# A change to a kernel

A Trainium2 kernel in raw Bass. Each change is traced through the code before it is run; then its result is given, and at the end why.

## The inputs

From the reference program:

~~~python
D_MODEL = 1024
BATCH = 1
SEQ = 256
DEPTH = 1
GDN_HEADS = 8
GDN_HEAD_DIM = 128
GDN_WIDTH = GDN_HEADS * GDN_HEAD_DIM
SSD_HEADS = 16
SSD_HEAD_DIM = 64
SSD_WIDTH = SSD_HEADS * SSD_HEAD_DIM
SSD_GROUPS = 2
SSD_STATE = 128
BC_WIDTH = SSD_GROUPS * SSD_STATE
MIX_WIDTH = GDN_WIDTH + SSD_WIDTH
CONV_K = 7
CHUNK = 64
N_EXPERTS = 16
EXPERT_FF = 512
EC_FACTOR = 2
EPS = 1e-6
DT_MIN = 1e-3
DT_MAX = 0.1
CONV_CH = 3 * GDN_WIDTH + SSD_WIDTH + 2 * BC_WIDTH
GATE_CH = GDN_WIDTH + SSD_WIDTH
SCALAR_CH = 4 * GDN_HEADS + 2 * SSD_HEADS
PROJ_OUT = CONV_CH + GATE_CH + SCALAR_CH
F32 = jnp.float32
DEPTH_2 = 2
BLOCK = 128
NEG = -1e30
MLA_HEADS = 8
MLA_Q_RANK = 256
MLA_KV_RANK = 128
MLA_NOPE = 64
MLA_ROPE = 32
MLA_V = 64
MLA_WIDTH = MLA_HEADS * MLA_V
ROPE_THETA = 10000.0
SWA_HEADS = 8
SWA_KV_HEADS = 2
SWA_GROUP = SWA_HEADS // SWA_KV_HEADS
SWA_HEAD_DIM = 64
SWA_WINDOW = 128
SWA_WIDTH = SWA_HEADS * SWA_HEAD_DIM
SWA_KV_WIDTH = SWA_KV_HEADS * SWA_HEAD_DIM
N_BRANCH = 3
def setup_inputs(seed=0):
    out = dict(first_inputs(seed))
    for name, value in second_inputs(seed + 1).items():
        if name != "x":
            out[name + "_2"] = value
    return out
def setup_inputs(seed=0):
    import zlib
    import numpy as np
    out = dict(_drawn_inputs(seed))
    spreads = {}
    factors = {'conv_b': 3.408,
     'gdn_norm_w': 4.728,
     'ssd_D': 5.606,
     'ssd_norm_w': 3.967,
     'norm2_w': 3.921,
     'b_ada_2': 2.773,
     'g_q_2': 8.0,
     'g_kv_2': 3.103,
     'sink_2': 28.578,
     'lam_k1_2': 8.0,
     'lam_k2_2': 19.842,
     'lam_q2_2': 2.817,
     'g_sub_2': 3.165}
    for name, (base, spread) in spreads.items():
        noise = np.random.default_rng([zlib.crc32(name.encode()), seed]).standard_normal(out[name].shape)
        drawn = base * np.exp(spread * noise) if base else spread * noise
        out[name] = __import__('jax').numpy.asarray(drawn.astype(out[name].dtype))
    for name, factor in factors.items():
        out[name] = (out[name] * factor).astype(out[name].dtype)
    return out
~~~

## The kernel

This version passes the check below. Parts that the changes do not touch are left out, as marked.

~~~python
import math
from contextlib import ExitStack
import concourse.bass as bass
from concourse import mybir
import numpy as np
P = 128
F32 = mybir.dt.float32
F32R = mybir.dt.float32r
ALU = mybir.AluOpType
ACT = mybir.ActivationFunctionType
AX_X = mybir.AxisListType.X
EPS = 1e-6
# ... lines 13 to 15 left out
DK = D // P
# ... lines 17 to 20 left out
CONV_CH = 3 * GH * GD + SH * SP_ + 2 * SG * P
CT = CONV_CH // P
GATE_CH = GH * GD + SH * SP_
# ... lines 24 to 48 left out
COLW = 512
# ... lines 50 to 57 left out
MODS = 3 * DK
V_GSUB = V_BADA + L2 * MODS
V_C = V_GSUB + L2
class Steps:
    def __init__(self, sem, names):
        self.sem, self.names, self.n = sem, names.split(), 0
    def at(self, name, r=0):
        return r * len(self.names) + self.names.index(name) + 1
    def one(self, name):
        due = self.names[self.n % len(self.names)]
        assert due == name, (due, name)
        self.n += 1
        return 1
# ... lines 71 to 79 left out
def constants_mixer():
    i = np.arange(P)
    row, col = i[:, None], i[None, :]
    eye = np.eye(P)
# ... lines 84 to 112 left out
def stream_plan():
    plan = [("w_in", 0, 0, DK, n * COLW, COLW) for n in range((CONV_CH + GATE_CH) // COLW)]
# ... lines 115 to 118 left out
    for g in range(NE // EG):
        for e in range(g * EG, (g + 1) * EG, 2):
            plan += [(w, (e, e + 1), k, DK // 2, 0, FF) for w, k in pair_order(e)]
        for e in range(g * EG, (g + 1) * EG, 2):
            plan += [("w_down", (e, e + 1), k, FF // P // 2, 0, D) for k in (0, FF // P // 2)]
    for l in range(L2):
        for b in range(3):
            section = [("w_in_2", l, 0, DK, c0, n) for c0, n in SECTIONS[b]]
            plan += section if b == 0 else section[1:]
            gate = [("w_in_2", l, 0, DK, GATES0 + b * D + c * COLW, COLW) for c in range(2)]
            latent = [("w_uq_2", l, 0, RQ // P, 0, HM * QK_M), ("w_ukv_2", l, 0, RKV // P, 0, HM * (NOPE + VM))]
            plan += gate[0:1] + latent + gate[1:] if b == 0 else gate
            if b < 2:
                plan.append(("w_in_2", l, 0, DK, *SECTIONS[b + 1][0]))
            plan.append((("w_o_mla_2", "w_o_swa_2", "w_o_diff_2")[b], l, 0, BRANCH // P, 0, D))
        plan += [("w_out_2", l, 0, DK, half * COLW, COLW) for half in range(2)]
    return plan
# ... lines 136 to 139 left out
def hybrid_kernel(nc, A, out, scratch):
    plan = stream_plan()
    parts_of = [(n, i, -(-k * w // HI)) for n, (name, _, _, k, _, w) in enumerate(plan) if name in SPLIT
                for i in range(-(-k * w // HI))]
    n1, n2 = (next(n for n, block in enumerate(plan) if block[0] == name) for name in ("w_gate", "w_in_2"))
    slot = [n % 2 if n < n1 else RING if n == n1 + 5 else (n - n1 + (2 if n < n1 + 5 else 1)) % RING if n < n2 else (n - n2) % (RING - 1) for n in range(len(plan))]
    slot = [{4: 0, 0: 4}.get(s, s) if n1 <= n < n2 else s for n, s in enumerate(slot)]
    ctx = ExitStack()
    with ctx:
        def sem(name):
            return ctx.enter_context(nc.semaphore(name))
# ... lines 151 to 156 left out
        bank = [ctx.enter_context(nc.psum_tensor(f"bank{i}", [P, 512], F32)) for i in range(8)]
# ... lines 158 to 167 left out
        cols = sb("cols", 4 * P)
        eye = sb("eye", P)
        small = sb("small", 64)
        ccol = sb("ccol", DK)
        modc = sb("modc", L2 * MODS)
        g_sub = sb("g_sub", L2)
        one32 = sb("one32", 1)
# ... lines 175 to 177 left out
        with ExitStack() as st:
# ... lines 179 to 201 left out
            ntmp = sb("ntmp", 2, 512, where=st)
# ... lines 203 to 205 left out
            with ExitStack() as s2:
                rows = sb("rows", 4, P, where=s2)
# ... lines 208 to 230 left out
            X, Y = ([four(free, 2048 + 1024 * i + 512 * s) for s in range(2)] for i in range(2))
# ... lines 232 to 251 left out
        with ExitStack() as st:
# ... lines 253 to 273 left out
            relb = small[:, 48:48 + HS + HD]
            same = small[:, 32:32 + NE]
# ... lines 276 to 314 left out
        gmask = {b: tri[:, 6 + 2 * i:8 + 2 * i, :] for i, b in enumerate(LEVELS)}
        own = tri[:, 6 + 2 * len(LEVELS), :]
        blocks, inverses = (nc.dram_tensor(n, (P, SQ * SQ), F32, kind="Internal").ap() for n in ("blocks", "inverses"))
# ... lines 318 to 330 left out
        def parts(block):
            name, i, k0, nk, c0, n = block
# ... lines 333 to 335 left out
        def arrived(n):
            return 16 * sum(len(parts(plan[m])) for m in range(n + 1) if slot[m] == slot[n])
        def block_free(n):
            if plan[n][0] in SPLIT:
                return hi_read, max(h for h, part in enumerate(parts_of) if part[0] == n) + 1
            return used, sum(block[0] not in SPLIT for block in plan[:n + 1])
# ... lines 342 to 344 left out
        for h, (n, i, m) in enumerate(parts_of):
            name, l, _, _, c0, w = plan[n]
# ... lines 347 to 355 left out
        def part_views(h):
            n, i, m = parts_of[h]
            nk, w = plan[n][3], plan[n][5]
# ... lines 359 to 363 left out
        front_pe = Steps(sem("front_pe"), "cols x0 x1 x2 x3 scal cs rows")
        front_act = Steps(sem("front_act"), "rms n0 n1 n2 n3 n4 n5 n6 n7 beta lnd eg ed")
        front_dve = Steps(sem("front_dve"), "cols xn0 xn1 g gc halves rows done")
# ... lines 367 to 375 left out
        gate_pe = Steps(sem("gate_pe"), "block")
        gate_act = Steps(sem("gate_act"), "block")
# ... lines 378 to 398 left out
        ssd_dx_pool = Steps(sem("ssd_dx_pool"), "chunk")
        ssdo_dve, ssdy_dve = Steps(sem("ssdo_dve"), "unit"), Steps(sem("ssdy_dve"), "state")
        ssdh_pe, ssdh_act = Steps(sem("ssdh_pe"), "cb"), Steps(sem("ssdh_act"), "cb")
# ... lines 402 to 413 stand in the diff
        mix_sums = Steps(sem("mix_sums"), "ssd")
        mixT_pe = Steps(sem("mixT_pe"), "bank")
# ... lines 416 to 419 left out
        wo_first, wo_hi, wo_lo, wo_read = Steps(sem("wo_first"), "piece"), Steps(sem("wo_hi"), "piece"), Steps(sem("wo_lo"), "piece"), sem("wo_read")
        n_out = next(n for n, block in enumerate(plan) if block[0] == "w_out")
# ... lines 422 to 427 stand in the diff
        N_MOE, N_ATT, N_BIAS = 1, 1 + 2 + 4, 2
        pre_pe = Steps(sem("pre_pe"), "table b0 b1 b2 b3 b4 b5 b6 b7 b8 b9 b10 b11 g0 g1 g2 g3")
# ... lines 430 to 432 left out
        rt_act = Steps(sem("rt_act"), "n0 n1 n2 squares exp hi0 hi1")
# ... lines 434 to 447 left out
        ln_act = Steps(sem("ln_act"), "n0 n1 n2 n3")
# ... lines 449 to 504 left out
        def tap(n, j):
            c = V_CW + j // V_CW_TILE * P + j % V_CW_TILE * CT + n
            return cols[:, c:c + 1]
        block = ctx.enter_context(nc.Block())
        @block.sync
        def _(sp):
            sp.dma_start(xres[:], A["x"][0].rearrange("(t p) d -> p t d", p=P)).then_inc(load_x, 16)
            sp.dma_start(eye[:], A["tri"][:, 0, :]).then_inc(load_eye, 16)
            for i, (name, at, lo, n) in enumerate(ROW_LOADS):
                sp.dma_start(rows[at % P:at % P + n, at // P, :], A[name + "_rows"][lo:lo + n, :]).then_inc(load_rows, 16)
            sp.dma_start(wscal[:], A["w_in"][0].rearrange("(k p) n -> p k n", p=P)[:, :, PROJ - SCAL:PROJ]
                         ).then_inc(load_small, 16)
            for dst, name in ((brow, "dtb"), (arow, "alog"), (drow, "ssd_D")):
                lo = 0
                for part in (A[name] if isinstance(A[name], list) else [A[name]]):
                    n = part.shape[-1]
                    sp.dma_start(dst[:, lo:lo + n], part.to_broadcast([P, n])).then_inc(load_small, 16)
                    lo += n
            for n, (name, _, _, nk, _, w) in enumerate(plan):
                if slot[n] in slot[:n]:
                    sp.wait_ge(*block_free(max(m for m in range(n) if slot[m] == slot[n])))
                if n == n1:
                    sp.wait_ge(mix_ssd.sem, 1)
                if n >= n1 and slot[n] == RING - 1 and RING - 1 not in slot[n1:n]:
                    sp.wait_ge(out_pe.sem, 4)
                for i, src in enumerate(parts(plan[n])):
                    dst = ring[slot[n]][:, i * nk * w:(i + 1) * nk * w]
# ... lines 532 to 537 stand in the diff
                    for i in range(2):
                        sp.dma_start(w_r[:, :, i * NE:(i + 1) * NE], A["w_router"][0].rearrange("(k p) e -> p k e", p=P)
                                     ).then_inc(load_router, 16)
                    sp.dma_start(slots[:], A["slots"]).then_inc(load_router, 16)
                    sp.dma_start(n2_rows[:], A["norm2_w"][0].rearrange("(p k) -> p k", p=P)).then_inc(load_router, 16)
            sp.wait_ge(cmb_dve.sem, cmb_dve.at("done1"))
            for i in range(4):
                t, half = i // 2, i % 2
                sp.wait_ge(x_done, i + 1)
                sp.dma_start(out[0, t * P:(t + 1) * P, half * COLW:(half + 1) * COLW], xres[:, t, half * COLW:(half + 1) * COLW]
                             ).then_inc(stored, 16)
            sp.wait_ge(stored, 4 * 16)
        @block.tensor
        def _(pe):
            taken = [0]
            def take(name):
                n = taken[0]
                taken[0] += 1
                got, _, _, nk, _, w = plan[n]
                assert got == name, (got, name)
                nk *= len(parts(plan[n]))
# ... lines 559 to 566 left out
            def take_split(name):
                n = taken[0]
                taken[0] += 1
                assert plan[n][0] == name and parts_of[part[0]][:2] == (n, 0), (plan[n], name)
# ... lines 571 to 581 left out
            def mm(o, lhsT, rhs, start=True, stop=True):
                return release(nc.tensor.matmul(o, lhsT, rhs, start=start, stop=stop))
# ... lines 584 to 587 left out
            def tr(o, i):
                return release(nc.tensor.transpose(o, i, eye[0:i.shape[0], 0:i.shape[0]]))
            pe.wait_ge(load_eye, 16)
            pe.wait_ge(load_rows, 16 * N_ROWS)
            for i, n in enumerate(ROWS_IN):
                last = tr(bank[7][:, i * P:i * P + n], rows[0:n, i, :])
            last.then_inc(front_pe.sem, front_pe.one("cols"))
# ... lines 595 to 618 left out
            def norm_pair(i):
                pe.wait_ge(norm_sq.sem, i + 1)
                if i == 0:
                    pe.wait_ge(front_dve.sem, front_dve.at("rows"))
# ... lines 623 to 627 left out
            for n in range(CONV_CH // COLW):
# ... lines 629 to 636 left out
                if n == 1:
                    pe.wait_ge(load_tri, 16)
                    pe.wait_ge(front_dve.sem, front_dve.at("g"))
                    for i, m in enumerate(("fw", "bw", "ones")):
                        last = mm(bank[5][:, i * 96:(i + 1) * 96], TRI[m], g[:].rearrange("p c n -> p (c n)"))
                    last.then_inc(front_pe.sem, front_pe.one("cs"))
                if n == 3:
# ... lines 644 to 646 left out
                    last.then_inc(front_pe.sem, front_pe.one("rows"))
# ... lines 648 to 724 left out
            def ada_rows(n, r):
                w = take("w_ada_2")
                if n == 0:
                    pe.wait_ge(c_ready, 2)
                if r and (n == ADA_LAST or n == ADA[r][0]):
                    for s in range(2):
                        pe.wait_ge(gdn_act[s].sem, gdn_act[s].at("Q2", r - 1))
                if n:
                    pe.wait_ge(ada_act.sem, n)
                for k in range(DK):
                    j = k % 4
# ... lines 736 to 748 stand in the diff
                for d in range(2):
                    b = bank[1 + u % 2 + 3 * d]
# ... lines 751 to 757 left out
            for r in range(GH // 2):
                n0, n1_, n2_ = ADA[r]
                ada_rows(n0, r)
                for s in range(2):
# ... lines 762 to 764 left out
                    if r:
                        pe.wait_ge(d_.sem, d_.at("o", r - 1))
# ... lines 767 to 773 stand in the diff
                    p_, d_, a_ = gdn_pe[s], gdn_dve[s], gdn_act[s]
                    pe.wait_ge(d_.sem, d_.at("G5", r))
                    for i in range(4):
                        last = mm(q4(B_[s], i), Yf[s][:, i, :], G[s][:, i, :])
                    last.then_inc(p_.sem, p_.one("X5"))
# ... lines 779 to 786 stand in the diff
                    p_, d_, a_ = gdn_pe[s], gdn_dve[s], gdn_act[s]
                    pe.wait_ge(a_.sem, a_.at("X5", r))
                    for i in range(4):
                        last = mm(q4(A_[s], i), LT[:, h, i, :], X[s][:, i, :])
                    last.then_inc(p_.sem, p_.one("P6"))
                for s in range(2):
                    p_, d_, a_ = gdn_pe[s], gdn_dve[s], gdn_act[s]
                    pe.wait_ge(d_.sem, d_.at("G6", r))
# ... lines 795 to 808 stand in the diff
                for s in range(2):
                    h = 2 * r + s
                    p_, d_, a_ = gdn_pe[s], gdn_dve[s], gdn_act[s]
                    pe.wait_ge(d_.sem, d_.at("us", r))
                    for i, (c, d) in enumerate(FIRST):
                        last = mm(q4(A_[s], i), knat[:, c, h * GD:(h + 1) * GD], LT[:, h, i, :])
                    last.then_inc(p_.sem, p_.one("S"))
                for s in range(2):
# ... lines 817 to 819 left out
                    for i, (c, d) in enumerate(SECOND):
                        last = mm(q4(B_[s], i), cT[:, KT0 + h, c * P:(c + 1) * P], LT[:, h, 2 + i, :])
                    last.then_inc(p_.sem, p_.one("K2"))
                    for i, (c, d) in enumerate(SECOND):
                        last = mm(q4(D_[s], i), cT[:, QT0 + h, c * P:(c + 1) * P], LT[:, h, 2 + i, :])
                    last.then_inc(p_.sem, p_.one("Q2"))
                for s in range(2):
# ... lines 827 to 829 left out
                    for i, (c, d) in enumerate(SECOND):
# ... lines 831 to 834 left out
                for s in range(2):
# ... lines 836 to 839 left out
                    for c, (f, w_) in enumerate(((0, 3), (2, 1))):
# ... lines 841 to 846 left out
            ada_rows(ADA_LAST, GH // 2)
            for gi in range(SG):
                for c in range(TT):
                    last = mm(q4(bank[0], 2 * gi + c), cT[:, BT0 + gi, c * P:(c + 1) * P], cT[:, CT0 + gi, c * P:(c + 1) * P])
# ... lines 851 to 857 stand in the diff
                    pe.wait_ge(mix_ssd.sem, 1)
                if i in (1, 2):
                    pe.wait_ge(ssd_exp.sem, 6 + i)
# ... lines 861 to 866 left out
            for u in range(8):
# ... lines 868 to 875 left out
                    pe.wait_ge(ssds_act.sem, v + 1)
                    mm(bank[3][:], cT[:, CT0 + v // 2, (1 - sd) * P:(2 - sd) * P], hst[v % 2]
                       ).then_inc(ssds_pe.sem, ssds_pe.one("y"))
# ... lines 879 to 887 stand in the diff
                for c in range(TT):
                    for j in range(2):
                        h = 2 * u + j
# ... lines 891 to 990 left out
            def modulation_gates():
                pe.wait_ge(pre_dve.sem, pre_dve.at("mod"))
                pe.wait_ge(sw_dve.sem, 2)
                for i in range(4):
# ... lines 995 to 999 left out
                    for j in range(4):
                        c = l * MODS + 2 * DK + 4 * half + j
                        last = mm(q4(bank[7 if i % 2 == 0 else 3], j), modc[:, c:c + 1].to_broadcast([P, P]), eye[:])
# ... lines 1003 to 1016 left out
            for gi in range(NE // EG):
                if gi:
                    pe.wait_ge(ex_dve.sem, ex_dve.at("h", gi - 1))
                for pair in range(2):
                    for i_block, (name, k0) in enumerate(pair_order(gi * EG + 2 * pair)):
# ... lines 1022 to 1074 left out
            def at(pair, *index):
                return [v[index] for v in pair]
# ... lines 1077 to 1111 left out
            def first_jobs(l, t, sections):
# ... lines 1113 to 1115 left out
                for ws, (kind, lo, n, _, _) in zip(sections, proj_jobs(0)[t]):
# ... lines 1117 to 1121 left out
                    for c in range(m):
                        if t == 0:
                            ws.append(next_part())
                        for k in range(DK):
                            if ws is sections[0] and c == 0 and k == DK // 2:
# ... lines 1127 to 1131 left out
                        elif ws is sections[1] and c == 0:
                            normed_transposes(l, 1)
                    last.then_inc(pj_pe.sem, pj_pe.one("job"))
            for l in range(L2):
# ... lines 1136 to 1140 left out
                for b in range(3):
# ... lines 1142 to 1145 left out
                    for section in proj_jobs(b)[1:] if b else []:
# ... lines 1147 to 1152 left out
                        elif m == 1:
                            w = next_part()
                            for kind, lo, n, t, _ in section:
                                o = job_bank()
                                for i in range(1 if kind == "T" else TT):
                                    for k in range(DK):
                                        if kind == "T":
# ... lines 1160 to 1214 left out
                            last.then_inc(tq_pe.sem, tq_pe.one("bank"))
# ... lines 1216 to 1288 left out
                        last.then_inc(ot_pe.sem, ot_pe.one("bank"))
# ... lines 1290 to 1306 left out
                        last.then_inc(ot_pe.sem, ot_pe.one("bank"))
# ... lines 1308 to 1333 left out
                        last.then_inc(yt_pe.sem, yt_pe.one("bank"))
# ... lines 1335 to 1352 left out
        @block.scalar
        def _(act):
# ... lines 1355 to 1361 left out
            def warm(fn):
                f(small[:, 20:21], one32[:], fn)
# ... lines 1364 to 1366 left out
            for t in range(TT):
                link(f(xn[:, t, :], xres[:, t, :], ACT.Square, accum_out=small[:, t:t + 1]))
            rms(small[:, 0:2], small[:, 2:4], D).then_inc(front_act.sem, front_act.one("rms"))
            act.wait_ge(front_dve.sem, front_dve.at("cols"))
            for k in range(DK):
                if k % 2 == 0:
                    act.wait_ge(front_pe.sem, front_pe.at(f"x{k // 2}"))
                f(xT[:, k, :], bank[k // 2][:, k % 2 * T:(k % 2 + 1) * T], ACT.Copy, scale=cols[:, V_N1 + k:V_N1 + k + 1]
                  ).then_inc(front_act.sem, front_act.one(f"n{k}"))
            f(ccol[:], cols[:, V_C:V_C + DK], ACT.Silu).then_inc(c_ready, 1)
# ... lines 1377 to 1408 left out
            for n in range(CT):
# ... lines 1410 to 1417 left out
                f(acc[:, i, :], raw[:, i, 0:T], ACT.Identity, scale=cols[:, V_CW + n:V_CW + n + 1],
                  bias=cols[:, V_CB + n:V_CB + n + 1]).then_inc(conv_tap0.sem, 1)
# ... lines 1420 to 1433 left out
            def gate_tile_out(n, t):
                act.wait_ge(gate_pe.sem, 2 * n + t + 1)
                f(gates[:, t, n * COLW:(n + 1) * COLW], bank[4 + 2 * (n % 2) + t][:], ACT.Silu).then_inc(gate_act.sem, 1)
# ... lines 1437 to 1439 left out
            def nat_copy(i):
                dst, t0, t, q = NAT[i]
                act.wait_ge(nat_pe.sem, i + 1)
                if dst is bnat:
# ... lines 1444 to 1474 left out
            def delta_squares(r):
                for s in range(2):
                    h = 2 * r + s
                    act.wait_ge(gdn_dve[s].sem, gdn_dve[s].at("o", r))
                    for t in range(TT):
                        last = f(cT[:, h, t * P:(t + 1) * P], onat[:, t, h * GD:(h + 1) * GD], ACT.Square,
                                 accum_out=small[:, 8 + t * GH + h:9 + t * GH + h])
                return last
            for r in range(GH // 2):
                if r:
                    delta_squares(r - 1)
                def each():
                    for s in range(2):
# ... lines 1488 to 1493 stand in the diff
                if n1_ is not None:
                    rows_out(n1_)
# ... lines 1496 to 1498 left out
                rows_out(n2_)
# ... lines 1500 to 1510 left out
                for s, h, p_, d_, a_, o_ in each():
                    act.wait_ge(p_.sem, p_.at("Q2", r))
                    for i, (c, d) in enumerate(((1, 0), (0, 1))):
# ... lines 1514 to 1531 left out
            f(cbs.rearrange("p g n -> p (g n)"), bank[0][:], ACT.Copy).then_inc(ssdh_act.sem, ssdh_act.one("cb"))
            ssd_exps(1)
            rows_out(ADA_LAST)
            state_copy(0)
            delta_squares(GH // 2 - 1).then_inc(mix_act.sem, mix_act.one("gdn"))
            def mix_copy(i):
# ... lines 1538 to 1541 left out
                if i < 4:
                    last = f(mixT_hi[0][:, 2 * i:2 * i + 2, :], b[:].rearrange("p (a n) -> p a n", a=2), ACT.Copy,
                             scale=cols[:, V_GDN:V_GDN + 1])
                else:
                    for j in range(2):
                        v = V_SSD + 2 * (i - 4) + j
                        last = f(mixT_hi[1][:, 2 * (i - 4) + j, :], b[:, j * T:(j + 1) * T], ACT.Copy, scale=cols[:, v:v + 1])
# ... lines 1549 to 1564 left out
            r_ = small[:, 24:24 + TT * SG]
# ... lines 1566 to 1574 left out
            def token_squares(q):
                half, t = q // 2, q % 2
                act.wait_ge(out_dve.sem, q + 1)
                return f(xn2[:, t, half * COLW:(half + 1) * COLW], xres[:, t, half * COLW:(half + 1) * COLW], ACT.Square,
                         scale=1.0 / math.sqrt(D), accum_out=small[:, q:q + 1])
            def token_copies(b):
                act.wait_ge(rt_pe.sem, rt_pe.at(f"x{b}"))
                for j in range(2):
                    k = 2 * b + j
                    last = f(xT[:, k, :], bank[b][:, j * T:(j + 1) * T], ACT.Copy, scale=cols[:, V_N2 + k:V_N2 + k + 1])
# ... lines 1585 to 1593 left out
            def high_part(t):
                f(xn2[:, t, :], xres[:, t, :], ACT.Copy, scale=small[:, 6 + t:7 + t])
                f(xn2_hi[:, t, :], xres[:, t, :], ACT.Copy, scale=small[:, 6 + t:7 + t]).then_inc(rt_act.sem, rt_act.one(f"hi{t}"))
            act.wait_ge(rt_dve.sem, rt_dve.at("max"))
            for t in range(TT):
                last = f(aff[:, t, :], aff[:, t, :], ACT.Exp, scale=small[:, 6 + t:7 + t], accum_out=stat[:, 2 + t:3 + t])
# ... lines 1600 to 1629 left out
            def combine_squares(t):
                act.wait_ge(cmb_dve.sem, cmb_dve.at(f"h{t}"))
                link(f(hid[:].rearrange("p a n -> p (a n)"), xres[:, t, :], ACT.Square, accum_out=small[:, 8 + t:9 + t]))
                rms(small[:, 8 + t:9 + t], small[:, 10 + t:11 + t], D).then_inc(cmb_act.sem, cmb_act.one(f"t{t}"))
# ... lines 1634 to 1639 left out
            def ln_squares(l, t):
# ... lines 1641 to 1644 left out
                link(f(hid[:].rearrange("p a n -> p (a n)") if l == t == 0 else xn3[:, t, :], xres[:, t, :], ACT.Square,
                       accum_out=small[:, t:t + 1]))
                rms(small[:, t:t + 1], small[:, 2 + t:3 + t], D).then_inc(ln_rms.sem, ln_rms.one(f"t{t}"))
            def ln_copies(l, t):
                for i in range(2):
                    act.wait_ge(ln_pe.sem, ln_pe.at(f"x{2 * t + i}", l))
                    for j in range(4):
                        k = 4 * i + j
                        last = f(xT[:, k, t * P:(t + 1) * P], bank[2 * t + i][:, j * P:(j + 1) * P], ACT.Identity,
                                 scale=s_col[:, l, k:k + 1], bias=modc[:, l * MODS + k:l * MODS + k + 1])
                    last.then_inc(ln_act.sem, ln_act.one(f"n{2 * t + i}"))
            def latent_squares(t):
                act.wait_ge(pj_act.sem, pj_act.n)
                for i, (lo, n) in enumerate(((0, RQ), (RQ, RKV))):
# ... lines 1659 to 1667 left out
            for l in range(L2):
                for b in range(3):
# ... lines 1670 to 1690 left out
                    if b == 0:
                        act.wait_ge(mp_pe.sem, mp_pe.at("c0", l))
                        for i in range(2):
                            v = V_GQ + 2 * l + i
                            last = f(cqT[:, i, :], bank[0][:, i * T:(i + 1) * T], ACT.Copy, scale=cols[:, v:v + 1])
                        last.then_inc(mp_act.sem, mp_act.one("c0"))
                        act.wait_ge(mp_pe.sem, mp_pe.at("c1", l))
                        f(cqT[:, 2, :], bank[1][:, 0:T], ACT.Copy, scale=cols[:, V_GKV + l:V_GKV + l + 1]
# ... lines 1699 to 1708 left out
                              ACT.Copy).then_inc(tq_act.sem, tq_act.one("bank"))
# ... lines 1710 to 1733 left out
                          scale=g_sub[:, l:l + 1] if b == 2 else 1.0).then_inc(ot_act.sem, ot_act.one("bank"))
# ... lines 1735 to 1787 left out
                      ).then_inc(yt_act.sem, yt_act.one("bank"))
# ... lines 1789 to 1803 left out
        @block.vector
        def _(dve):
# ... lines 1806 to 1822 left out
            nc.vector.memset(one32[:], 1.0 / 32).then_inc(c_ready, 1)
            dve.wait_ge(front_act.sem, front_act.at("rms"))
            dve.wait_ge(front_pe.sem, front_pe.at("cols"))
            for i, n in enumerate(ROWS_IN):
                last = nc.vector.tensor_copy(cols[:, i * P:i * P + n], bank[7][:, i * P:i * P + n])
            last.then_inc(front_dve.sem, front_dve.one("cols"))
            inverse(small[:, 2:4])
            for t in range(TT):
                ts(xn[:, t, :], xres[:, t, :], small[:, 2 + t:3 + t], None, ALU.mult
# ... lines 1832 to 1837 left out
            tt(sz[:, :, 0:NSC], scal[:, :, 2 * GH:SCAL], brow[:].unsqueeze(1).to_broadcast(both), ALU.add).then_inc(front_sz, 1)
            dve.wait_ge(front_sz, 1)
            dve.wait_ge(front_sl, 1)
            link(stt(out=dt[:], in0=sz[:], scalar=0.0, in1=sl[:], op0=ALU.max, op1=ALU.add))
# ... lines 1842 to 1854 left out
            def decay_factors():
                dve.wait_ge(load_tri, 16)
                nc.vector.tensor_copy(eye_r[:, 0, :], tri[:, 0, :])
                tt(hot_r[0:2 * NSC, :], tri[0:2 * NSC, 0, 0:NSC], tri[0:2 * NSC, 0, NSC:2 * NSC], ALU.add)
# ... lines 1859 to 1871 left out
            for n in conv_mine(False):
# ... lines 1873 to 1879 left out
                if n == 12:
                    dve.wait_ge(front_pe.sem, front_pe.at("rows"))
                    nc.vector.tensor_copy(gT_r[0:2 * NSC].rearrange("p c n -> p (c n)"), bank[5][0:2 * NSC, 0:T]
                                          ).then_inc(front_dve.sem, front_dve.one("rows"))
                dve.wait_ge(conv_tap0.sem, n + 1)
                for j in range(1, CONV_K):
                    ins = stt(out=acc[:, n % 4, :], in0=raw[:, n % 4, j:j + T], scalar=tap(n, j), in1=acc[:, n % 4, :],
                              op0=ALU.mult, op1=ALU.add)
# ... lines 1888 to 1904 left out
            for n in (2, 4, 8):
# ... lines 1906 to 1924 left out
                link(nc.vector.tensor_reduce(tv, terms, AX_X, ALU.add))
                products(V, 0, step, tv, 0, n * n, n)
                link(nc.vector.tensor_reduce(sub(V, n, [step, nb], [SQ, n], [1, n]), terms, AX_X, ALU.add, negate=True))
            n, m = SQ // 2, SQ // 4
            for c0, nk in ((0, m), (m, n)):
                cube = sub(prod, 0, [m * nk, n], [nk, m], [1, nk])
                link(tt(cube, sub(Uin, n, [SQ, n], [0, m], [1, nk]), sub(V, n * (SQ + 1) + c0, [0, n], [1, m], [SQ, nk]), ALU.mult))
                link(nc.vector.tensor_reduce(sub(T1, c0, [n, n], [1, m]), cube, AX_X, ALU.add))
            for r0, nk in ((0, n), (m, m)):
                cube = sub(prod, 0, [n * nk, m], [nk, n], [1, nk])
                link(tt(cube, sub(V, r0 * (SQ + 1), [SQ, m], [0, n], [1, nk]), sub(T1, r0 * n, [0, m], [1, n], [n, nk]), ALU.mult))
                last = nc.vector.tensor_reduce(sub(V, n + r0 * SQ, [SQ, m], [1, n]), cube, AX_X, ALU.add, negate=True)
# ... lines 1937 to 1947 left out
            for r in range(GH // 2):
                def each():
                    for s in range(2):
                        yield s, 2 * r + s, gdn_pe[s], gdn_dve[s], gdn_act[s], gdn_pool[s]
# ... lines 1952 to 1974 stand in the diff
                        last = ts(LT[:, h, i, :], bank[6 + s][:, i * P:(i + 1) * P], bed[:, i, i * GH + h:i * GH + h + 1],
                                  None, ALU.mult)
                    last.then_inc(d_.sem, d_.one("us"))
                for s, h, p_, d_, a_, o_ in each():
                    dve.wait_ge(p_.sem, p_.at("K2", r))
                    for i, (c, d) in enumerate(((1, 0), (0, 1))):
                        last = stt(out=R[s][:, i, :], in0=bank[1 + 3 * s][:, i * P:(i + 1) * P],
                                   scalar=neg_eg[:, c, d * GH + h:d * GH + h + 1], in1=vnat[:, c, h * GD:(h + 1) * GD],
                                   op0=ALU.mult, op1=ALU.add)
# ... lines 1984 to 1988 left out
                for s, h, p_, d_, a_, o_ in each():
                    dve.wait_ge(p_.sem, p_.at("o", r))
                    dve.wait_ge(a_.sem, a_.at("Q2", r))
                    tt(onat[:, :, h * GD:(h + 1) * GD], bank[3 * s][:, 0:2 * P].rearrange("p (c n) -> p c n", c=TT),
                       QS[s][:], ALU.add).then_inc(d_.sem, d_.one("o"))
            def ssd_out(u):
# ... lines 1995 to 1998 left out
                tt(yv, yv, bank[6 + u % 2][:, 0:TT * 2 * SP_].rearrange("p (c n) -> p c n", c=TT), ALU.add
                   ).then_inc(ssdo_dve.sem, ssdo_dve.one("unit"))
            def ssd_sum(u):
                dve.wait_ge(ssd_exp.sem, u + 1)
                tt(EE[u % 2][:, 0], EE[u % 2][:, 0], EE[u % 2][:, 1], ALU.add).then_inc(ssd_sum_dve.sem, ssd_sum_dve.one("unit"))
            def delta_gates(i):
                if i == 0:
                    dve.wait_ge(delta_norm, 1)
                for h in (2 * i, 2 * i + 1):
                    for c in range(TT):
                        gv, o = (v[:, c, h * GD:(h + 1) * GD] for v in (gates, onat))
                        last = stt(out=gv, in0=o, scalar=small[:, 8 + c * GH + h:9 + c * GH + h], in1=gv, op0=ALU.mult, op1=ALU.mult)
                last.then_inc(mix_gdn.sem, mix_gdn.one("pair"))
            def mix_low(i):
                dve.wait_ge(mixT_act.sem, i + 1)
                b = mix_bank[i]
                if i < 4:
                    last = stt(out=mixT_r[:, 2 * i:2 * i + 2, :], in0=b[:].rearrange("p (a n) -> p a n", a=2),
                               scalar=cols[:, V_GDN:V_GDN + 1], in1=mixT_hi[0][:, 2 * i:2 * i + 2, :].bitcast(F32),
                               op0=ALU.mult, op1=ALU.subtract)
                else:
                    for j in range(2):
                        v = V_SSD + 2 * (i - 4) + j
                        last = stt(out=mixT_r[:, 2 * i + j, :], in0=b[:, j * T:(j + 1) * T], scalar=cols[:, v:v + 1],
                                   in1=mixT_hi[1][:, 2 * (i - 4) + j, :].bitcast(F32), op0=ALU.mult, op1=ALU.subtract)
                last.then_inc(mixT_dve.sem, mixT_dve.one("bank"))
            def out_low(q):
# ... lines 2026 to 2031 stand in the diff
                if u >= 2:
                    dve.wait_ge(ssd_y_pe.sem, ssd_y_pe.at("y", u - 2))
# ... lines 2034 to 2036 left out
                if u % 2:
# ... lines 2038 to 2041 left out
                    tt(yint[v][:].rearrange("p (h n) -> p h n", h=8), bank[3][:].rearrange("p (h n) -> p h n", h=8),
                       eg[:, c2, col:col + 8].unsqueeze(2).to_broadcast([P, 8, SP_]), ALU.mult
# ... lines 2044 to 2051 stand in the diff
                    delta_gates(u - 2)
            ssd_out(7)
            for i in range(4):
# ... lines 2055 to 2058 left out
            for v in range(4):
                yv = ynat[:, 1 - v % 2, v // 2 * 512:(v // 2 + 1) * 512]
                last = tt(yv, yv, yint[v][:], ALU.add)
# ... lines 2062 to 2067 left out
            r_ = small[:, 24:24 + TT * SG]
            nc.vector.tensor_reduce(r_, sq.rearrange("p c (h n) -> p (c h) n", h=SG), AX_X, ALU.add
# ... lines 2070 to 2085 left out
            tt(table[0:n, :], bank[2][0:n, :], rel_c[0:n, 2 * T:4 * T], ALU.add
               ).then_inc(pre_dve.sem, pre_dve.one("table"))
            nc.vector.tensor_reduce(same, eye[:].rearrange("p (j e) -> p e j", j=4)[:, 0:NE, :], AX_X, ALU.add
                                    ).then_inc(rt_dve.sem, rt_dve.one("same"))
            for q in range(4):
                half, t = q // 2, q % 2
                dve.wait_ge(out_pe.sem, q + 1)
                v = xres[:, t, half * COLW:(half + 1) * COLW]
                tt(v, v, out_bank[q][:], ALU.add).then_inc(out_dve.sem, out_dve.one("q"))
            dve.wait_ge(rt_pe.sem, rt_pe.at("x3"))
            for j in range(2):
                k = 6 + j
                last = ts(xT[:, k, :], bank[3][:, j * T:(j + 1) * T], cols[:, V_N2 + k:V_N2 + k + 1], None, ALU.mult)
            last.then_inc(rt_dve.sem, rt_dve.one("n3"))
            nc.vector.memset(ones_t[:], 1.0)
            nc.vector.memset(small[:, 60:61], 0.0)
# ... lines 2102 to 2106 left out
            link(nc.vector.tensor_reduce(stat[:, 0:2], lg, AX_X, ALU.max))
# ... lines 2108 to 2118 left out
            link(tt(work[0:NE, :], src[0:NE, :], small[0:NE, 60:61].to_broadcast([NE, T]), ALU.is_lt))
            link(nc.vector.tensor_tensor_scan(seqs[0:NE, :], ones_t[0:NE, :], work[0:NE, :], 0.0, ALU.mult, ALU.add))
# ... lines 2121 to 2136 left out
            nc.vector.tensor_reduce(lsum[:].rearrange("p a l -> p (a l)"), lam[:, 0:2].rearrange("p a l n -> p (a l) n"),
                                    AX_X, ALU.add).then_inc(pre_dve.sem, pre_dve.one("lam"))
            link(tt(modc[:], modc[:], cols[:, V_BADA:V_BADA + L2 * MODS], ALU.add))
            dve.wait_ge(pre_act.sem, pre_act.at("lam"))
            link(tt(nlam[:], lsum[:, 1], lsum[:, 0], ALU.subtract))
            for l in range(L2):
                ts(nlam[:, l:l + 1], nlam[:, l:l + 1], -LAM_INIT[l], None, ALU.add)
                ts(g_sub[:, l:l + 1], cols[:, V_GSUB + l:V_GSUB + l + 1], 1.0 - LAM_INIT[l], None, ALU.mult)
                last = stt(out=s_col[:, l], in0=modc[:, l * MODS + DK:l * MODS + 2 * DK], scalar=1.0,
                           in1=cols[:, V_GPRE + l * DK:V_GPRE + (l + 1) * DK], op0=ALU.add, op1=ALU.mult)
# ... lines 2147 to 2164 left out
            def combine(i):
# ... lines 2166 to 2168 left out
                last = tt(v, v, cmb_bank[i][:], ALU.add)
                if half:
                    last.then_inc(cmb_dve.sem, cmb_dve.one(f"h{t}"))
            def final_norm(t):
                dve.wait_ge(cmb_act.sem, cmb_act.at(f"t{t}"))
                inverse(small[:, 10 + t:11 + t])
                stt(out=xres[:, t, :], in0=xres[:, t, :], scalar=small[:, 10 + t:11 + t], in1=f_norm[:], op0=ALU.mult,
# ... lines 2176 to 2181 left out
            def rotate(x1, x2, shape, o1, o2):
# ... lines 2183 to 2194 left out
                link(tt(o2, w[2], w[3], ALU.add))
            def normed_tokens(l, t):
                dve.wait_ge(ln_rms.sem, ln_rms.at(f"t{t}", l))
                inverse(small[:, 2 + t:3 + t])
                ts(xn3[:, t, :], xres[:, t, :], small[:, 2 + t:3 + t], None, ALU.mult).then_inc(ln_dve.sem, ln_dve.one(f"xn{t}"))
# ... lines 2200 to 2214 left out
            for l in range(L2):
                for b in range(3):
                    n_b = 3 * l + b
                    if b == 0:
# ... lines 2219 to 2222 left out
                        for t in range(TT):
                            for i, (lo, n) in enumerate(((0, RQ), (RQ, RKV))):
# ... lines 2225 to 2243 left out
                    def maxima(u):
# ... lines 2245 to 2250 left out
                        if b:
# ... lines 2252 to 2256 left out
                            for m in range(2):
                                last = tt(prob[:, u % 2, m, :], bank[m][:, 0:T], bv[:, m, :], ALU.add)
                            link(last)
                            s_ = prob[:, u % 2]
                        link(nc.vector.tensor_reduce(nmx[:, u % 2, :], s_, AX_X, ALU.max))
# ... lines 2262 to 2264 left out
                        if b == 1:
                            link(ins)
                            ins = tt(smx[:, t, 2 * i:2 * i + 2], nmx[:, u % 2, :], sink[:, l, 2 * i:2 * i + 2], ALU.add)
                        ins.then_inc(un_max.sem, un_max.one("unit"))
                    def differ(u):
# ... lines 2270 to 2276 left out
                        stt(out=p0, in0=p0, scalar=r_[:, 0:1], in1=p1, op0=ALU.mult, op1=ALU.add
                            ).then_inc(un_a.sem, un_a.one("unit"))
                    def token_out(t):
# ... lines 2280 to 2291 left out
                        else:
                            if b == 1:
                                dve.wait_ge(to_act.sem, to_act_at[n_b] + t + 1)
                                link(tt(ssum[:, t, :], ssum[:, t, :], smx[:, t, :], ALU.add))
# ... lines 2296 to 2325 left out
                        ins.then_inc(os_dve.sem, os_dve.one("bank"))
# ... lines 2327 to 2368 left out
                        dve.wait_ge(w2_act.sem, w2_act.at(("half", "rms")[half] + str(t), l))
# ... lines 2370 to 2391 left out
        def _(pool):
# ... lines 2393 to 2455 left out
            nc.gpsimd.memset(small[:, 62:63], -0.5).then_inc(pool_chain, 1)
# ... lines 2457 to 2460 left out
            nc.gpsimd.tensor_tensor(r_, r_, small[:, 62:63].to_broadcast([P, TT * GH]), ALU.pow).then_inc(delta_norm, 1)
# ... lines 2462 to 2479 left out
            nc.gpsimd.tensor_tensor(r_, r_, small[:, 62:63].to_broadcast([P, TT]), ALU.pow).then_inc(token_norm, 1)
# ... lines 2481 to 2495 left out
            for q in range(2 * len(parts_of)):
                n = parts_of[q // 2][0]
                raw_, _, hi = piece(q)
                if q % 2 == 0:
# ... lines 2500 to 2505 left out
                    if plan[n][0] == "w_out_2" and home == "q0" or home == "p":
                        pool.wait_ge(un_V.sem, 8 * (3 * plan[n][1] + (3 if home == "q0" else 0)))
                    if home == "g":
                        pool.wait_ge(bo_dve.sem, 12 * plan[n][1])
# ... lines 2510 to 2538 left out
~~~

## The check

Each version is built for the chip and then run in the instruction-level simulator with its race detector on. The run must end, and the outputs must be finite and agree with the reference within bounds. A version can fail by a data race, a semaphore race, a deadlock, NaN or inf, wrong values, a read of memory that it has not written, or a refusal by the build. The simulator fills memory that was never written with NaN and refuses most reads of bytes that still belong to an earlier tile. The race detector takes semaphore waits and drains, with what follows from them, as order. Queue order serves between TensorE's matmuls and transposes, except in the row-tile case below; on another engine it does not order a compute instruction's write after an earlier compute instruction's read, whatever the distance. It also counts as data races, when nothing orders them, two engines on one PSUM bank and 32-partition quadrant, reads included; two matmuls from different row tiles of one tiling mode into one bank and quadrant; and two Pool instructions in which different Q7 cores both read or both write the same 16 partitions, the cores being counted from each operand's start partition. A wait on an engine's compute instruction covers its earlier compute instructions. Most reads of SBUF or PSUM bytes last written under another tensor's name are refused, padding included.

## Change 1, to the kernel above

~~~diff
--- before.py
+++ after.py
@@ -402,12 +402,18 @@
         ssds_pe = Steps(sem("ssds_pe"), "h y")
         ssds_pool = Steps(sem("ssds_pool"), "xw")
         ssds_act = Steps(sem("ssds_act"), "h")
-        ada_pe = Steps(sem("ada_pe"), "rows cols")
+        ada_pe = Steps(sem("ada_pe"), "rows")
         ada_act = Steps(sem("ada_act"), "rows")
         ada_dve = Steps(sem("ada_dve"), "cols")
         c_ready = sem("c_ready")
         ADA = [(0, None, 1), (2, 3, 4), (5, 6, 7), (8, 9, 10)]
         ADA_LAST = 11
+        N_ADA = ADA_LAST + 1
+        ada_out = [sem("ada_out_even"), sem("ada_out_odd")]
+        ada_in, ada_turned, fours_made = sem("ada_in"), sem("ada_turned"), sem("fours_made")
+        ada_store = nc.dram_tensor("ada_store", (4 * N_ADA, COLW), F32, kind="Internal").ap()
+        ada_all = ntmp[0:4 * N_ADA, 0, :]
+        fours = small[0:4 * N_ADA, 32:32 + N_ADA]
         mix_act = Steps(sem("mix_act"), "gdn ssd")
         mix_gdn, mix_ssd = Steps(sem("mix_gdn"), "pair"), Steps(sem("mix_ssd"), "mixed")
         delta_norm, token_norm = sem("delta_norm"), sem("token_norm")
@@ -422,6 +428,7 @@
         def wo_piece(q):
             n, at = n_out + q // 4, q % 4 * HI // 2
             return [v[slot[n]][:, at:at + HI // 2].rearrange("p (k n) -> p k n", k=2) for v in (ring, ring_r)] + [wo_home[q % 4]]
+        n_ada = next(n for n, block in enumerate(plan) if block[0] == "w_ada_2")
         out_pe = Steps(sem("out_pe"), "q")
         out_dve = Steps(sem("out_dve"), "q")
         load_moe, load_att, load_router, load_bias = sem("load_moe"), sem("load_att"), sem("load_router"), sem("load_bias")
@@ -532,6 +539,14 @@
                     if not isinstance(plan[n][1], tuple):
                         dst = dst.rearrange("p (k n) -> p k n", k=nk)
                     sp.dma_start(dst, src).then_inc(landed[slot[n]], 16)
+                if 0 <= n - n_ada - 2 < N_ADA:
+                    m = n - n_ada - 2
+                    sp.wait_ge(ada_act.sem, m + 1)
+                    sp.dma_start(ada_store[4 * m:4 * m + 4, :], ntmp[0:P:32, m % 2, :]).then_inc(ada_out[m % 2], 16)
+                if n == n_ada + 2 + ADA_LAST:
+                    for half in ada_out:
+                        sp.wait_ge(half, 16 * N_ADA // 2)
+                    sp.dma_start(ada_all, ada_store).then_inc(ada_in, 16)
                 if n == 0:
                     sp.dma_start(tri[:], A["tri"]).then_inc(load_tri, 16)
                 if n == 1:
@@ -736,13 +751,12 @@
                     last = mm(bank[6][32 * j:32 * j + 32, :], ccol[:, k:k + 1].to_broadcast([P, 32]), w[:, k, :], k < 4, k >= 4)
                 last.then_inc(ada_pe.sem, ada_pe.one("rows"))
                 block_read()
-            def ada_cols(n):
-                pe.wait_ge(ada_act.sem, n + 1)
-                if n:
-                    pe.wait_ge(ada_dve.sem, n)
+            def ada_turn():
+                pe.wait_ge(ada_in, 16)
+                pe.wait_ge(fours_made, 1)
                 for i in range(4):
-                    last = mm(bank[7][:, i:i + 1], ntmp[:, n % 2, i * P:(i + 1) * P], one32[:])
-                last.then_inc(ada_pe.sem, ada_pe.one("cols"))
+                    last = mm(bank[0][:, i * N_ADA:(i + 1) * N_ADA], ada_all[:, i * P:(i + 1) * P], fours)
+                last.then_inc(ada_turned, 1)
             def ssd_args(u):
                 if u >= 2:
                     pe.wait_ge(ssd_exp.sem, u - 1)
@@ -767,7 +781,6 @@
                     for i in range(4):
                         last = mm(q4(A_[s], i), LT[:, h, i, :], Xf[s][:, i, :])
                     last.then_inc(p_.sem, p_.one("P5"))
-                ada_cols(n0)
                 if n1_ is not None:
                     ada_rows(n1_, r)
                 for s in range(2):
@@ -779,8 +792,6 @@
                     for i in range(4):
                         last = mm(q4(C_[s], i), G[s][:, i, :], Yf[s][:, i, :])
                     last.then_inc(p_.sem, p_.one("Y5"))
-                if n1_ is not None:
-                    ada_cols(n1_)
                 ada_rows(n2_, r)
                 for s in range(2):
                     h = 2 * r + s
@@ -795,14 +806,13 @@
                     for i in range(4):
                         last = mm(q4(C_[s], i), G[s][:, i, :], Y[s][:, i, :])
                     last.then_inc(p_.sem, p_.one("Y6"))
-                ada_cols(n2_)
                 FIRST = [(0, 0), (1, 1)]
                 SECOND = [(1, 0), (0, 1)]
                 for s in range(2):
                     h = 2 * r + s
                     p_, d_, a_ = gdn_pe[s], gdn_dve[s], gdn_act[s]
                     pe.wait_ge(a_.sem, a_.at("Y6", r))
-                    pe.wait_ge(ada_dve.sem, n2_ + 1)
+                    pe.wait_ge(ada_act.sem, n2_ + 1)
                     for i, (c, d) in enumerate(FIRST):
                         last = mm(q4(D_[s], i), Y[s][:, 2 * c + d, :], vnat[:, c, h * GD:(h + 1) * GD])
                     last.then_inc(p_.sem, p_.one("u"))
@@ -851,7 +861,7 @@
             last.then_inc(ssdh_pe.sem, 1)
             def mix_transposes(i, b):
                 if i == 0:
-                    pe.wait_ge(ssdh_act.sem, 1)
+                    pe.wait_ge(ada_dve.sem, 1)
                 if i < 4:
                     pe.wait_ge(mix_gdn.sem, i + 1)
                 if i == 4:
@@ -879,9 +889,10 @@
                 if u + 2 < 8:
                     ssd_args(u + 2)
                 if u == 0:
-                    ada_cols(ADA_LAST)
-                if u == 1:
-                    pe.wait_ge(ada_dve.sem, ADA_LAST + 1)
+                    pe.wait_ge(ada_act.sem, ADA_LAST + 1)
+                if u == 3:
+                    pe.wait_ge(ssdh_act.sem, 1)
+                    ada_turn()
                 pe.wait_ge(ssd_w_dve.sem, u + 1)
                 if u >= 2:
                     pe.wait_ge(ssdo_dve.sem, u - 1)
@@ -1488,6 +1499,8 @@
                         yield s, 2 * r + s, gdn_pe[s], gdn_dve[s], gdn_act[s], gdn_pool[s]
                 def rows_out(n):
                     act.wait_ge(ada_pe.sem, ada_pe.at("rows", n))
+                    if n >= 2:
+                        act.wait_ge(ada_out[n % 2], 16 * (n // 2))
                     f(ntmp[:, n % 2, :], bank[6][:], ACT.Copy).then_inc(ada_act.sem, ada_act.one("rows"))
                 n0, n1_, n2_ = ADA[r]
                 rows_out(n0)
@@ -1952,23 +1965,16 @@
                 def masked(s, b):
                     return tt(G[s].rearrange("p (c d) n -> p c (d n)", c=TT), bank[3 * s][:].rearrange("p (c n) -> p c n", c=TT),
                               gmask[b].rearrange("p d n -> p (d n)").unsqueeze(1).to_broadcast([P, TT, 2 * P]), ALU.mult)
-                def ada_out(n):
-                    dve.wait_ge(ada_pe.sem, ada_pe.at("cols", n))
-                    nc.vector.tensor_copy(modc[:, 4 * n:4 * n + 4], bank[7][:, 0:4]).then_inc(ada_dve.sem, ada_dve.one("cols"))
                 for s, h, p_, d_, a_, o_ in each():
                     dve.wait_ge(p_.sem, p_.at("P5", r))
                     masked(s, 5).then_inc(d_.sem, d_.one("G5"))
                 n0, n1_, n2_ = ADA[r]
-                ada_out(n0)
                 for s, h, p_, d_, a_, o_ in each():
                     dve.wait_ge(p_.sem, p_.at("Y5", r))
                     nc.vector.tensor_copy(Y[s], bank[2 + 3 * s][:].rearrange("p (i n) -> p i n", i=4)).then_inc(d_.sem, d_.one("Y5"))
-                if n1_ is not None:
-                    ada_out(n1_)
                 for s, h, p_, d_, a_, o_ in each():
                     dve.wait_ge(p_.sem, p_.at("P6", r))
                     masked(s, 6).then_inc(d_.sem, d_.one("G6"))
-                ada_out(n2_)
                 for s, h, p_, d_, a_, o_ in each():
                     dve.wait_ge(p_.sem, p_.at("u", r))
                     for i in range(2):
@@ -2026,6 +2032,8 @@
                 raw_, lo, hi = wo_piece(q)
                 dve.wait_ge(*((wo_first.sem, q + 1) if q < 4 else (wo_hi.sem, q - 3)))
                 tt(lo, raw_, hi.bitcast(F32), ALU.subtract).then_inc(wo_lo.sem, wo_lo.one("piece"))
+            nc.vector.tensor_reduce(fours, eye[0:4 * N_ADA, 0:4 * N_ADA].rearrange("p (n j) -> p n j", j=4), AX_X, ALU.add
+                                    ).then_inc(fours_made, 1)
             ssd_sum(0)
             dve.wait_ge(ssdh_act.sem, 1)
             for u in range(8):
@@ -2044,8 +2052,10 @@
                        ).then_inc(ssdy_dve.sem, ssdy_dve.one("state"))
                 if u < 7:
                     ssd_sum(u + 1)
-                if u == 0:
-                    ada_out(ADA_LAST)
+                if u == 3:
+                    dve.wait_ge(ada_turned, 1)
+                    nc.vector.tensor_copy(modc[:].rearrange("p (n i) -> p i n", i=4), bank[0][:, 0:4 * N_ADA].rearrange("p (i n) -> p i n", i=4)
+                                          ).then_inc(ada_dve.sem, ada_dve.one("cols"))
                 if u:
                     ssd_out(u - 1)
                 if 2 <= u < 6:
~~~

### Trace

1. The hunks in order.
 - Semaphores: `ada_pe` keeps only "rows". New are `ada_out[0/1]`, `ada_in`, `ada_turned`, `fours_made`, a DRAM tensor `ada_store` (48 x 512), and the views `ada_all = ntmp[0:48, 0, :]` and `fours = small[0:48, 32:44]`.
 - `n_ada` is the first w_ada_2 block.
 - The sync loop gains a store per ada block and one load back.
 - `ada_cols` becomes `ada_turn`, into bank 0 columns 0 to 47.
 - The TensorE calls to `ada_cols` go, and the wait before "u" becomes `ada_act` n2_+1.
 - `mix_transposes(0)` waits on `ada_dve` 1 instead of `ssdh_act` 1.
 - The SSD loop has an `ada_act` wait at u=0 and the turn at u=3.
 - ScalarE `rows_out` waits on `ada_out` for n >= 2.
 - VectorE loses `ada_out(n)`, makes `fours`, and copies bank 0 to `modc` at u=3.

2. Arithmetic. MODS is 24, so `modc` has 48 columns and there are 12 blocks of 4 columns. Bank 6 partitions 32j to 32j+31 all hold the same partial sum, over k=j and k=j+4. The old product took all 128 rows times 1/32. The store takes rows 0, 32, 64, 96 into `ada_store[4m:4m+4]`. `fours[p, n]` sums eye[p, 4n..4n+3], which is 1 exactly when p//4 = n. Then bank 0 column i*12+n on partition q is the sum of the four partials of block n at i*128+q. The copy through "p (n i) -> p i n" puts that at `modc[:, 4n+i]`, where the old copy put it. The shapes are [128, 4, 12] on both sides. The values agree.

3. Operand legality. `ntmp[0:P:32, m % 2, :]` steps partitions in dim 0 only. The Trainium skill's DMA page says the DGE takes the partition from dim 0, and the warned case is a later dim stepping partitions. Each row is a contiguous 2 KiB run, and the DRAM side is [4, 512]. The matmul has K=48, stationary 48 x 128 and moving 48 x 12, both starting at partition 0, fp32 into one bank. VectorE reads 48 columns of PSUM and writes fp32. All of it is legal.

4. Does a store race with the rewriting of `ntmp`? Block m=0: ScalarE writes half 0 and `ada_act` reaches 1. Sync, at n = n_ada+2, waits for 1 and stores with `ada_out[0]` += 16. `rows_out(2)` waits `ada_out[0]` >= 16. Middle, m=6: it waits 48, the stores 0, 2 and 4. Last, m=11: it waits `ada_out[1]` >= 80, the stores 1, 3, 5, 7 and 9. The rewrite is always behind the completed store of the same half.

5. Can two DMAs fill one wait? Store m+2 is issued after `ada_act` m+3, which follows ScalarE's wait for store m's full count. So one store per semaphore is in flight, and the intermediate-count hazard does not arise. The final waits are 16*12//2 = 96 each, met by six stores each.

6. Load back. It is issued after both 96 waits, so every `ada_store` row is in place before it is read. Half 0's last writer is `rows_out(10)`, covered by `ada_act` 12, and its last reader is store 10, covered by 96. `rows_out(11)` writes half 1. `ada_all` is written in full, 48 x 512, under the name `ntmp`, before TensorE reads it behind `ada_in` 16. Other tenants of `ntmp`'s bytes are in left-out lines.

7. Does sync stall the ring into a cycle? At n = n_ada+2+m it has already waited for block m's slot (two slots, `n % 2`), has loaded block n, and then waits for `rows_out(m)`. That needs `ada_rows(m)` and, for m >= 2, store m-2, issued two blocks earlier. What stays unloaded is block m+3, and `ada_rows(m+3)` itself waits for `ada_act` m+3, so `rows_out(m)` cannot depend on it. The cycle does not close.

8. The last trips, m=10 and 11, fall on the two blocks after the ada blocks. `wo_piece`, with q up to 15, shows w_out spans four blocks from `n_out`, and TensorE takes w_out after w_ada_2. The plan lines themselves are left out. If those two precede n1, the load back comes before sync's `mix_ssd` wait at n1, as it has to: `mix_transposes(0)` now waits for the turn.

9. SSD loop, TensorE against VectorE. TensorE u=0 waits `ada_act` 12. ScalarE reaches `rows_out(ADA_LAST)` after the cb copy and `ssd_exps(1)`; the old `ada_cols(ADA_LAST)` waited for the same count there. At u=3 TensorE waits `ssdh_act` 1, `ada_in` and `fours_made`; VectorE made `fours` before `ssd_sum(0)`. VectorE at u=3 first does `ssd_sum(4)`, needing `ssd_exp` 5; args(4) was issued at TensorE u=2. It then waits `ada_turned`. TensorE issues the turn before its `ssd_w_dve` wait at u=3, and the sync side needs nothing from the loop. No cycle shows.

10. Bank 0. The cb product was read by ScalarE, closed by `ssdh_act` 1 before the turn. The args use banks 1, 2, 4 and 5, y uses bank 3, outputs use 6 and 7. VectorE's read of bank 0 follows `ada_turned`, and the next writer, `mix_transposes(0)`, waits `ada_dve` 1. Could that call sit before u=3 and block itself? Its call lines are left out; calls i=1 and 2 wait `ssd_exp` 7 and 8, whose args are issued at u=4 and u=5, which places the group late.

11. Removed waits. "u" writes D_[s], banks 6 and 7. `ada_act` n2_+1 covers ScalarE's read of bank 6. Bank 7 no longer holds columns, so nothing is lost there. The u=1 wait guarded the same bank 7 use; bank 6 is guarded at u=0.

12. `fours` and `same` share `small` columns 32 to 43. `same` is written by VectorE after its `ada_turned` wait, so after TensorE's read. Eye was loaded before TensorE's "cols", for which VectorE waited. The printed statistics use 0 to 28, 48 onward and 60 to 62. Columns 32 to 43 have no other printed user at this time.

13. Weighing: values, counts and semaphore order all close on printed lines. The riskiest new access is the DMA into `ntmp` half 0, closed by the two `ada_out` waits of 96 and by `ada_in` before the turn. What remains is hidden tenancy of `ntmp` or `small` and the hidden call place of `mix_transposes(0)`. The forecast is a pass.

Verdict before the run: it passes the check (chance of passing: 79 in 100).

### Result

The version passed the check. It also gave the right result on a Trainium2 chip.

## Why change 1 passed

A near version failed with a semaphore race:

~~~text
SemaphoreRace: Activation (I-7493) waits for semaphore $175 ada_out >= 16, which can be met by SP (I-110) (incremented it to 16) and also by SP (I-114) (incremented it to 32): on hardware the wait may pass after either.
~~~

From that version to this one:

~~~diff
--- before.py
+++ after.py
@@ -410,5 +410,6 @@
         ADA_LAST = 11
         N_ADA = ADA_LAST + 1
-        ada_out, ada_in, ada_turned, fours_made = sem("ada_out"), sem("ada_in"), sem("ada_turned"), sem("fours_made")
+        ada_out = [sem("ada_out_even"), sem("ada_out_odd")]
+        ada_in, ada_turned, fours_made = sem("ada_in"), sem("ada_turned"), sem("fours_made")
         ada_store = nc.dram_tensor("ada_store", (4 * N_ADA, COLW), F32, kind="Internal").ap()
         ada_all = ntmp[0:4 * N_ADA, 0, :]
@@ -542,7 +543,8 @@
                     m = n - n_ada - 2
                     sp.wait_ge(ada_act.sem, m + 1)
-                    sp.dma_start(ada_store[4 * m:4 * m + 4, :], ntmp[0:P:32, m % 2, :]).then_inc(ada_out, 16)
+                    sp.dma_start(ada_store[4 * m:4 * m + 4, :], ntmp[0:P:32, m % 2, :]).then_inc(ada_out[m % 2], 16)
                 if n == n_ada + 2 + ADA_LAST:
-                    sp.wait_ge(ada_out, 16 * N_ADA)
+                    for half in ada_out:
+                        sp.wait_ge(half, 16 * N_ADA // 2)
                     sp.dma_start(ada_all, ada_store).then_inc(ada_in, 16)
                 if n == 0:
@@ -1499,5 +1501,5 @@
                     act.wait_ge(ada_pe.sem, ada_pe.at("rows", n))
                     if n >= 2:
-                        act.wait_ge(ada_out, 16 * (n - 1))
+                        act.wait_ge(ada_out[n % 2], 16 * (n // 2))
                     f(ntmp[:, n % 2, :], bank[6][:], ACT.Copy).then_inc(ada_act.sem, ada_act.one("rows"))
                 n0, n1_, n2_ = ADA[r]
~~~

The easiest place to break is the reuse of the two `ntmp` halves. `rows_out(n)` may overwrite half `n % 2` only after the store of block n-2 has finished reading it.

In the near version every store incremented one semaphore, and ScalarE waited `ada_out >= 16 * (n - 1)`. For n=2 that is 16. Store 0 and store 1 touch different halves, and sync issues store 1 after `ada_act` 2 without waiting for store 0 to complete. Both can be in flight, so the engine completions of either can fill the count. The message says this: the wait for 16 "can be met by SP (I-110)" and "also by SP (I-114)", likely stores 0 and 1. The Trainium skill's DMA page gives the same rule: one semaphore per in-flight slot, because two DMAs sharing one can satisfy a wait before the first has landed.

Here `.then_inc(ada_out[m % 2], 16)` and `act.wait_ge(ada_out[n % 2], 16 * (n // 2))` give each half its own count. Store 2 needs `ada_act` 3, which follows the wait for store 0's 16, so only one store per semaphore is ever in flight. The final waits of 16 * 12 // 2 = 96 each match six stores.

The trace in hindsight. The forecast was right. Steps 4 and 5 decided it: per-half counts 16, 48 and 80 for n = 2, 6 and 11, and one store in flight per semaphore; both recount correctly. Step 9 misplaces `ssd_sum(4)` as VectorE's first work at u=3: the printed loop puts the `ssd_y_pe` wait and the odd-u bank 3 product before it.

Step 8 rested on the left-out plan lines for what follows the ada blocks, step 10 on the unprinted call place of `mix_transposes(0)`, and steps 6 and 12 on unseen tenants of `ntmp` and `small`. The pass settles these for the simulator: no deadlock, no race, no foreign bytes. The right result on the chip agrees for the runs made.

To carry over. When a two-slot staging buffer is drained by DMAs that can overlap, and a wait is for one slot's DMA alone, check that each slot has its own completion semaphore and that the slot's next DMA cannot be issued until the previous one's full count has been waited for.
